# A change to a kernel

A Trainium2 kernel in raw Bass. Each change is traced through the code before it is run; then its result is given, and at the end why.

## The inputs

From the reference program:

~~~python
D_MODEL = 1024
BATCH = 1
SEQ = 256
DEPTH = 4
N_MIXERS = 3
N_A = (DEPTH + 2) // 3
N_B = (DEPTH + 1) // 3
N_C = DEPTH // 3
N_HEADS = 16
HEAD_DIM = D_MODEL // N_HEADS
D_FF = ((8 * D_MODEL // 3 + 127) // 128) * 128
ROPE_THETA = 500000.0
ROT_DIM = HEAD_DIM // 4
Q_BLOCK = 128
EPS = 1e-6
NEG = -1e30
MOBA_BLOCK = 256
MOBA_TOPK = 3
MOBA_Q_CHUNK = 32
MLA_Q_RANK = 384
MLA_KV_RANK = 256
MLA_NOPE = 64
MLA_ROPE = 32
MLA_V = 64
MLA_IN = MLA_Q_RANK + MLA_KV_RANK + MLA_ROPE
DEPTH_2 = 2
HEAD_DIM_2 = 64
DA_HEADS = 4
DA_QK = HEAD_DIM_2
DA_V = 2 * HEAD_DIM_2
DA_WIDTH = DA_HEADS * DA_V
ROT_DIM_2 = HEAD_DIM_2 // 4
SC_WIDTH = 256
SC_GROUPS = 4
CONV_W = 3
GLA_HEADS = 4
GLA_DK = 32
GLA_DV = 64
GLA_KW = GLA_HEADS * GLA_DK
GLA_VW = GLA_HEADS * GLA_DV
GLA_GATE_RANK = 16
GLA_GATE_TEMP = 16.0
GLA_CHUNK = 64
MIX_WIDTH = DA_WIDTH + SC_WIDTH + GLA_VW
IN_WIDTH = 3088
PEER_HEADS = 8
PEER_NKEYS = 128
PEER_EXPERTS = PEER_NKEYS * PEER_NKEYS
PEER_HALF = 128
PEER_TOPK = 16
def setup_inputs(seed=0):
    out = dict(first_inputs(seed))
    for name, value in second_inputs(seed + 1).items():
        if name != "x":
            out[name + "_2"] = value
    return out
def setup_inputs(seed=0):
    import zlib
    import numpy as np
    out = dict(_drawn_inputs(seed))
    spreads = {}
    factors = {'mla_q_norm': 8.0,
     'mla_kv_norm': 5.017,
     'diff_norm_2': 4.348,
     'gla_b_gate_2': 2.971,
     'gla_norm_2': 6.99,
     'norm_ffn_2': 7.541}
    for name, (base, spread) in spreads.items():
        noise = np.random.default_rng([zlib.crc32(name.encode()), seed]).standard_normal(out[name].shape)
        drawn = base * np.exp(spread * noise) if base else spread * noise
        out[name] = __import__('jax').numpy.asarray(drawn.astype(out[name].dtype))
    for name, factor in factors.items():
        out[name] = (out[name] * factor).astype(out[name].dtype)
    return out
~~~

## The kernel

This version passes the check below. Parts that the changes do not touch are left out, as marked.

~~~python
import math
from contextlib import ExitStack
import numpy as np
import concourse.bass as bass
from concourse import mybir
# ... lines 6 to 11 stand in the diff
P = 128
D = 1024
TOK = 256
TT = TOK // P
KT = D // P
HEADS = 16
HD = D // HEADS
DEPTH, DEPTH2 = 4, 2
D_FF = ((8 * D // 3 + 127) // 128) * 128
FFN_STEP = 256
FFN_STEPS = D_FF // FFN_STEP
# ... lines 23 to 35 left out
PK_HEADS, NKEYS, TOPK = 8, 128, 16
EXPERTS = NKEYS * NKEYS
PICKS = PK_HEADS * TOPK
# ... lines 39 to 44 stand in the diff
NFREQ = 32
class Phase:
    def __init__(self, kind, i=None, j=None, which=None, gain=None, last=None):
        self.kind, self.i, self.j, self.which, self.gain, self.last = kind, i, j, which, gain, last
def panels_of(kind):
# ... lines 50 to 60 left out
        return [(512 * i, 512, "T") for i in range(4)]
# ... lines 62 to 96 stand in the diff
                   Phase("norm", gain=("norm_ffn_2", i)), Phase("peer", i=i)]
    phases.append(Phase("norm_final", gain=("norm_final_2", None), last=True))
    total = {}
    for n, ph in enumerate(phases):
        ph.n = n
        ph.at = dict(total)
# ... lines 103 to 105 left out
def build(nc, A, out, stop=None):
    phases = plan()[:stop]
    ctx = ExitStack()
    with ctx:
        def sb(name, shape, dt=F32):
            return ctx.enter_context(nc.sbuf_tensor(name, shape, dt))
        def sem(name):
            return ctx.enter_context(nc.semaphore(name))
        wide_ring = sb("wide_ring", [P, GSLOTS, KT, GCOLS])
        deep_ring = sb("deep_ring", [P, DSLOTS, DROWS // P, D])
        row_ring = wide_ring[:].rearrange("p a b c -> p (a b c)").rearrange("p (n d) -> p n d", d=D)
        resid = sb("resid", [P, TT, D])
# ... lines 118 to 123 stand in the diff
            assert at + n <= 18432, (at, shape)
            v = arena[:, at:at + n]
            names = " ".join("abcd"[:len(shape)])
            if len(shape) == 1:
# ... lines 128 to 135 stand in the diff
        core_c = cut(CORE + 1536, 2, TRI)
# ... lines 137 to 215 left out
        bank = [ctx.enter_context(nc.psum_tensor(f"bank{i}", [P, 512], F32)) for i in range(8)]
        acc = [[bank[0], bank[1]], [bank[2], bank[3]]]
        work = bank[4:8]
        S = {name: sem(name) for name in (
            "square_sum",
            "mean_square",
# ... lines 222 to 229 stand in the diff
            "deep",
            "resid",
# ... lines 232 to 266 left out
        wide_in = [sem(f"wide_in{i}") for i in range(GSLOTS)]
        deep_in = [sem(f"deep_in{i}") for i in range(DSLOTS)]
        gain_in = [sem(f"gain_in{i}") for i in range(2)]
        row_in = [sem(f"row_in{i}") for i in range(ROWSLOTS)]
        def seen(count):
            return max(count, 0)
        class Chain:
            def __init__(self, eng, name):
                self.eng, self.name, self.n = eng, name, 0
            def __call__(self, ins):
# ... lines 277 to 282 stand in the diff
            def of(kind, w, kt, src):
# ... lines 284 to 307 left out
        m2_out_groups = ([[m2_od[:, t, c * P:(c + 1) * P] for c in (2 * g, 2 * g + 1)
                           for t in range(TT)] for g in range(2)]
# ... lines 310 to 316 stand in the diff
                return P, mo_T[:, 2 * g:2 * g + 2].rearrange("p c t -> p (c t)"), 512
# ... lines 318 to 327 left out
            return P, pk_keysT[:, g], P
# ... lines 329 to 335 stand in the diff
                src = work[n % 4][0:parts, 0:cols]
                if len(dst.shape) == 3:
                    src = src.rearrange("p (a b) -> p a b", a=dst.shape[1])
                op(dst, src).then_inc(S[name], 1)
        wide_dmas, n = [], [0] * GSLOTS
        for ph in phases:
# ... lines 342 to 353 left out
        def _(sp):
# ... lines 355 to 380 left out
                    def step(n, s):
                        load_wide(ph, (n, s), gate_up(n))
                        load_deep(ph, (n, s), down)
# ... lines 384 to 408 left out
            else:
                sp.wait_ge(S["resid"], last.at.get("resid", 0) + RAISES[last.kind].get("resid", 0))
                src = resid
            sp.dma_start(out[0].rearrange("(t p) d -> p t d", p=P), src[:]).then_inc(S["stored"], 16)
            sp.wait_ge(S["stored"], 16)
# ... lines 414 to 434 stand in the diff
                        t = ph.at["wide"] + 2 * k + j
                        pe.wait_ge(S["wide_read"], seen(t - 3))
# ... lines 437 to 447 left out
                        else:
                            for c in range(kt):
# ... lines 450 to 470 stand in the diff
                    ins.then_inc(S["turned"], 1)
            def norm(ph):
                for t in range(TT):
# ... lines 474 to 516 stand in the diff
                    if s:
# ... lines 518 to 577 left out
            def softmax_heads(ph, qk, v, o):
                for i in range(HEADS + 3):
# ... lines 580 to 585 left out
                    if i >= 6 and (i - 6) % 4 == 0:
                        pe.wait_ge(S["mixed_read"], seen(ph.at.get("mixed_read", 0) + i - 2))
                        out_product(ph, (i - 6) // 4, o)
            def block_attention(ph):
                wide_products(ph)
# ... lines 591 to 598 stand in the diff
                softmax_heads(ph, qk, mo_v, oT)
            def latent_attention(ph):
                wide_products(ph)
# ... lines 602 to 609 stand in the diff
            def parallel_mixer(ph):
# ... lines 611 to 613 left out
                pe.wait_ge(S["wide_read"], at["wide_read"] + 14)
# ... lines 615 to 636 left out
                for t in range(TT):
                    for h in range(GLA_HEADS):
                        o = bank[1][:, t * 256 + h * 64:t * 256 + h * 64 + 64]
                        for kt in range(t + 1):
                            ins = mm(o, m2_AT[:, 0 if t == 0 else 1 + kt, h],
                                     m2_gv[:, kt, h * 64:h * 64 + 64], start=kt == 0, stop=kt == t,
                                     skip_group_check=True)
# ... lines 644 to 651 stand in the diff
# ... lines 652 to 654 left out
                    if u >= 3 and u % 2 == 1:
# ... lines 656 to 661 left out
                        mm(o[:, P:256], w[:, P:TOK], v[:, 0], start=True, stop=False,
                           skip_group_check=True)
                        mm(o[:, P:256], w[:, TOK:TRI], v[:, 1], start=False, stop=True,
# ... lines 665 to 672 stand in the diff
            def product_keys(ph):
                wide_products(ph)
# ... lines 675 to 682 stand in the diff
                    for i in range(4):
                        c = 4 * g + i
                        ins = mm(work[n % 4][:, i * P:(i + 1) * P], pk_qT[:, c, t * P:(t + 1) * P],
                                 pk_keysT[:, c % 2], start=True, stop=True, skip_group_check=True)
# ... lines 687 to 693 stand in the diff
        def _(act):
            chain = Chain(act, "act_chain")
            A_ = nc.scalar.activation
            def move(dst, src):
# ... lines 698 to 717 left out
            def norm(ph):
                wait_resid(act, ph)
                for t in range(TT):
                    act.wait_ge(S["normed"], ph.at.get("normed", 0))
# ... lines 722 to 744 stand in the diff
                    if i < HEADS:
                        act.wait_ge(S["masked"], at.get("masked", 0) + i + 1)
                        act.wait_ge(S["softplus"], seen(at.get("softplus", 0) + i - 1))
# ... lines 748 to 764 left out
            def move_probs(ph, h):
                act.wait_ge(S["probs_T"], ph.at.get("probs_T", 0) + h + 1)
                act.wait_ge(S["mixed"], seen(ph.at.get("mixed", 0) + h - 1))
                A_(core_c[:, h % 2], work[2][:, 0:TRI], ACT.Copy).then_inc(S["weights"], 1)
            def softmax_heads(ph):
                for i in range(HEADS + 1):
                    if i < HEADS:
                        act.wait_ge(S["probs_T"], seen(ph.at.get("probs_T", 0) + i - 1))
                        soft_exp(ph, i)
# ... lines 774 to 783 stand in the diff
# ... lines 784 to 787 left out
                A_(l, l, ACT.Ln, bias=1.0).then_inc(S["decay_l"], 1)
# ... lines 789 to 794 left out
                for n in range(1, 2 * NSUB):
                    m = 15 * i + n
                    act.wait_ge(S["ks_in"], seen(m))
                    w = P if n <= NSUB else TOK
                    k = m2_ks[:, m % 4, 0:w]
                    A_(k, k, ACT.Exp, scale=-1.0).then_inc(S["ks_exp"], 1)
# ... lines 801 to 819 stand in the diff
                    A_(pk_S[:, t, 4 * g:4 * g + 4].rearrange("p c n -> p (c n)"), work[n % 4][:, :],
                       ACT.Copy).then_inc(S["key_scores_read"], 1)
                for t in range(TT):
                    act.wait_ge(S["gate_exp_in"], seen(2 * ph.i + t + 1))
                    g = pk_gate[:, t]
                    A_(g, g, ACT.Exp).then_inc(S["gate_exp"], 1)
                for t in range(TT):
                    act.wait_ge(S["dots_moved"], seen(16 * (2 * ph.i + t) + 8))
                    act.wait_ge(S["row_used"], ph.at.get("row_used", 0) + 256 * t)
                    A_(pk_coef, pk_dot, ACT.Gelu).then_inc(S["gelu"], 1)
            act.wait_ge(S["trig_in"], 1)
            A_(trig[:].rearrange("p a t f -> p (a t f)"),
               ang[:, 2:4].rearrange("p a t f -> p (a t f)"), ACT.Sin).then_inc(S["trig"], 1)
# ... lines 833 to 839 stand in the diff
        def _(dve):
            V = nc.vector
            chain = Chain(dve, "dve_chain")
            def move(dst, src):
# ... lines 844 to 893 left out
                        V.tensor_copy(dst, b[:, 0:n]).then_inc(S["wide_read"], 1)
            def norm(ph):
# ... lines 896 to 898 left out
                V.tensor_scalar(small[:, 2:4], small[:, 0:2], 1.0 / D, EPS, ALU.mult,
                                ALU.add).then_inc(S["mean_square"], 1)
                dve.wait_ge(S["rstd"], at.get("rstd", 0) + 1)
                dve.wait_ge(gain_in[gslot], 16 * (at.get("gains", 0) // 2 + 1))
                to_resid = ph.kind == "norm_final" and not ph.last
                for t in range(TT):
                    V.scalar_tensor_tensor(out=(resid if to_resid else xn)[:, t], in0=resid[:, t],
# ... lines 906 to 912 stand in the diff
                    for h in range(2):
                        r = resid[:, t, h * 512:(h + 1) * 512]
# ... lines 915 to 936 stand in the diff
                p0 = HD * (h % 2)
                V.tensor_copy(o[p0:p0 + HD, h // 2], work[3][p0:p0 + HD, (h % 2) * TOK:(h % 2 + 1) * TOK]
                              ).then_inc(S["mixed_read"], 1)
            def stick_breaking(ph):
# ... lines 941 to 1005 left out
            def block_attention(ph):
                take_wide(ph)
                dve.wait_ge(S["wide_read"], ph.at["wide_read"] + 12)
                for t in range(TT):
                    x = mo_qk[:, t].rearrange("p (h d) -> p h d", d=HD)[:, :, 0:16]
                    ins = rotate(x, t, 8, FREQ_AT[0], mo_tmp)
# ... lines 1012 to 1018 stand in the diff
                                ALU.add).then_inc(S["mean_square"], 1)
            def latent_norms(ph):
                dve.wait_ge(S["wide_read"], ph.at["wide_read"] + 4)
# ... lines 1022 to 1030 left out
                dve.wait_ge(S["rstd"], ph.at["rstd"] + 1)
                for t in range(TT):
# ... lines 1033 to 1035 left out
                                               in1=mla_gain[:, a:b], op0=ALU.mult, op1=ALU.mult)
# ... lines 1037 to 1043 stand in the diff
                for t in range(TT):
                    r = ml_c[:, t, Q_RANK + KV_RANK:].unsqueeze(1).to_broadcast([P, HEADS, ROPE])
                    ins = V.tensor_copy(ml_k[:, t, :, 64:MLA_QK], r)
                ins.then_inc(S["rotated"], 1)
                for t in range(TT):
                    ins = rotate(ml_q[:, t, :, 64:MLA_QK], t, 16, FREQ_AT[1], ml_T[:, 0:2].rearrange(
                        "p a b -> p (a b)"))
# ... lines 1051 to 1057 stand in the diff
                take_wide(ph)
                dve.wait_ge(S["wide_read"], at["wide_read"] + 14)
# ... lines 1060 to 1161 left out
                for t in range(TT):
                    x = m2_qk[:, t].rearrange("p (h d) -> p h d", d=64)[:, :, 0:16]
                    ins = rotate(x, t, 8, FREQ_AT[2], m2_tmp.rearrange("p a b -> p (a b)"))
# ... lines 1165 to 1171 stand in the diff
                    if 1 <= u <= 2 * DA_HEADS:
# ... lines 1173 to 1200 left out
                V.tensor_scalar(small[:, 40:48], small[:, 32:40], 1.0 / DA_V, EPS, ALU.mult,
                                ALU.add).then_inc(S["mean_square"], 1)
                dve.wait_ge(S["rstd"], at["rstd"] + 2)
                keep = 1.0 - (0.8 - 0.6 * math.exp(-0.3 * i))
                chain(V.tensor_scalar(small[:, 48:56], small[:, 48:56], keep, None, ALU.mult))
                chain(V.tensor_tensor(o8, o8, small[:, 48:56].unsqueeze(2).to_broadcast([P, 8, DA_V]),
# ... lines 1207 to 1213 stand in the diff
                V.max_index(idx[:, 0:8], vals[:, 0:8], src)
# ... lines 1215 to 1217 left out
            def pick(ph, t):
# ... lines 1219 to 1249 left out
                dve.wait_ge(S["gate_exp"], seen(2 * ph.i + t + 1))
                chain(V.tensor_reduce(pk_den, g, AX, ALU.add))
                chain(V.reciprocal(pk_den, pk_den))
                chain(V.tensor_tensor(g, g, pk_den.unsqueeze(2).to_broadcast([P, PK_HEADS, TOPK]),
# ... lines 1254 to 1260 stand in the diff
                for t in range(TT):
                    with dve.Fori(0, PICKS // BURST) as r:
# ... lines 1263 to 1327 left out
            for i in range(DEPTH2):
                chain(V.tensor_tensor(minus_lam[:, i:i + 1], small[:, 25 + 2 * i:26 + 2 * i],
                                      small[:, 24 + 2 * i:25 + 2 * i], ALU.subtract))
                chain(V.tensor_scalar(minus_lam[:, i:i + 1], minus_lam[:, i:i + 1],
# ... lines 1332 to 1338 stand in the diff
        def _(pool):
            G = nc.gpsimd
            chain = Chain(pool, "pool_chain")
            def load_gain(ph):
                name, i = ph.gain
# ... lines 1344 to 1350 stand in the diff
                chain(G.affine_select(out=m, in_=m, pattern=pattern, compare_op=op, fill=fill,
# ... lines 1352 to 1381 left out
                G.tensor_tensor(dst, src, minus_half[:, 0:src.shape[1]], ALU.pow).then_inc(S["rstd"], 1)
            def gather(ph):
# ... lines 1384 to 1387 left out
                for t in range(TT):
                    pool.wait_ge(S["picked"], seen(2 * ph.i + t + 1))
                    for m in range(2):
# ... lines 1391 to 1412 left out
                        else:
                            with pool.Fori(0, PICKS // BURST // 2) as r:
# ... lines 1415 to 1421 stand in the diff
                        load_gain(norms[k + 1])
# ... lines 1423 to 1451 left out
~~~

## The check

Each version is built for the chip and then run in the instruction-level simulator with its race detector on. The run must end, and the outputs must be finite and agree with the reference within bounds. A version can fail by a data race, a semaphore race, a deadlock, NaN or inf, wrong values, a read of memory that it has not written, or a refusal by the build. The simulator fills memory that was never written with NaN and refuses most reads of bytes that still belong to an earlier tile. The race detector takes semaphore waits and drains, with what follows from them, as order. Queue order serves between TensorE's matmuls and transposes, except in the row-tile case below; on another engine it does not order a compute instruction's write after an earlier compute instruction's read, whatever the distance. It also counts as data races, when nothing orders them, two engines on one PSUM bank and 32-partition quadrant, reads included; two matmuls from different row tiles of one tiling mode into one bank and quadrant; and two Pool instructions in which different Q7 cores both read or both write the same 16 partitions, the cores being counted from each operand's start partition. A wait on an engine's compute instruction covers its earlier compute instructions. Most reads of SBUF or PSUM bytes last written under another tensor's name are refused, padding included.

## Change 1, to the kernel above

~~~diff
--- before.py
+++ after.py
@@ -6,6 +6,7 @@
 F32 = mybir.dt.float32
 U32 = mybir.dt.uint32
 I32 = mybir.dt.int32
+F32R = mybir.dt.float32r
 ALU = mybir.AluOpType
 ACT = mybir.ActivationFunctionType
 AX = mybir.AxisListType.X
@@ -39,6 +40,7 @@
 GSLOTS, GCOLS = 4, 512
 DSLOTS, DROWS = 2, 256
 ROWSLOTS = GSLOTS * KT * GCOLS // D
+NORMS = ("norm", "norm_ffn", "norm_final")
 BURST = 16
 FREQS = [16, ROPE, 16]
 FREQ_AT = [0, 8, 24]
@@ -62,35 +64,38 @@
     return [(0, 512, "rows"), (512, 512, "rows"), (1024, 512, "rows"), (1536, 512, "T"),
             (2048, 512, "T"), (2560, 512, "rows"), (3072, GLA_RANK, "narrow")]
 RAISES = {
-    "norm": dict(square_sum=2, mean_square=1, rstd=1, normed=2, turned=4, turned_act=2,
-                 turned_dve=2, gains=1),
+    "norm": dict(square_sum=2, mean_square=1, rstd=1, normed=2, turned=4, moved_even=2,
+                 moved_odd=2, gains=1),
+    "norm_ffn": dict(square_sum=2, mean_square=1, rstd=1, normed=2, turned=4, moved_even=2,
+                     moved_odd=2, gains=1, x_hi=4),
     "norm_final": dict(square_sum=2, mean_square=1, rstd=1, normed=2, gains=1),
     "ffn": dict(wide=2 * FFN_STEPS, wide_read=2 * FFN_STEPS, silu=2 * FFN_STEPS,
-                deep=FFN_STEPS, resid=4),
+                gated=2 * FFN_STEPS, hid_hi=2 * FFN_STEPS, deep=FFN_STEPS, resid=4, wide_hi=2 * FFN_STEPS,
+                wide_lo=2 * FFN_STEPS, deep_hi=FFN_STEPS, deep_lo=FFN_STEPS),
     "sb": dict(wide=12, wide_read=12, deep=4, resid=4, scores=HEADS, masked=HEADS, log1p=HEADS,
                softplus=HEADS, tail=HEADS, tail_read=HEADS, weights=HEADS, mixed=HEADS,
                mixed_read=HEADS),
-    "moba": dict(wide=12, wide_read=12, deep=4, resid=4, rotated=1, turned=8, turned_act=4,
-                 turned_dve=4, scores=HEADS, masked=HEADS, row_max=HEADS, exps=HEADS,
+    "moba": dict(wide=12, wide_read=12, deep=4, resid=4, rotated=1, turned=8, moved_even=4,
+                 moved_odd=4, scores=HEADS, masked=HEADS, row_max=HEADS, exps=HEADS,
                  probs=HEADS, probs_T=HEADS, weights=HEADS, mixed=HEADS, mixed_read=HEADS),
     "mla": dict(wide=18, wide_read=18, deep=4, resid=4, rotated=3, mean_square=1, rstd=1,
-                turned=20, turned_act=10, turned_dve=10,
+                turned=20, moved_even=10, moved_odd=10,
                 scores=HEADS, masked=HEADS, row_max=HEADS, exps=HEADS,
                 probs=HEADS, probs_T=HEADS, weights=HEADS, mixed=HEADS, mixed_read=HEADS),
     "mix2": dict(wide=14, wide_read=14, deep=4, resid=4, rotated=2, mean_square=2, rstd=2,
-                 turned=8, turned_act=4, turned_dve=4,
+                 turned=8, moved_even=4, moved_odd=4,
                  scores=8, masked=8, row_max=8, exps=8, probs=8, probs_T=4, weights=4,
                  mixed=4, mixed_read=4),
-    "peer": dict(wide=8, wide_read=8, turned=2, turned_act=1, turned_dve=1, key_scores=8,
+    "peer": dict(wide=8, wide_read=8, turned=2, moved_even=1, moved_odd=1, key_scores=8,
                  key_scores_read=8, row_used=4 * PICKS),
 }
 def plan():
     phases = []
     for i in range(DEPTH):
-        phases += [Phase("norm", gain=("norm_ffn1", i)), Phase("ffn", which=1, i=i),
+        phases += [Phase("norm_ffn", gain=("norm_ffn1", i)), Phase("ffn", which=1, i=i),
                    Phase("norm", gain=("norm_mix", i)),
                    Phase(("sb", "moba", "mla")[i % 3], i=i, j=i // 3),
-                   Phase("norm", gain=("norm_ffn2", i)), Phase("ffn", which=2, i=i)]
+                   Phase("norm_ffn", gain=("norm_ffn2", i)), Phase("ffn", which=2, i=i)]
     phases.append(Phase("norm_final", gain=("final_norm", None), last=False))
     for i in range(DEPTH2):
         phases += [Phase("norm", gain=("norm_mix_2", i)), Phase("mix2", i=i),
@@ -118,6 +123,14 @@
         xn = sb("xn", [P, TT, D])
         xT = sb("xT", [P, KT, TOK])
         gains = sb("gains", [P, 2, D])
+        with ExitStack() as ffn_stage:
+            def split(name, shape):
+                return [ffn_stage.enter_context(nc.sbuf_tensor(f"{name}_{part}", shape, F32R))
+                        for part in ("hi", "lo")]
+            wide_hi, wide_lo = split("wide", [P, 2, KT, 2, P])
+            deep_hi, deep_lo = split("deep", [P, DROWS // P, D])
+            x_hi, x_lo = split("x", [P, KT, TOK])
+            hid_hi, hid_lo = split("hid", [P, 4, TOK])
         arena = sb("arena", [P, 18432])
         def cut(at, *shape):
             n = int(np.prod(shape))
@@ -128,8 +141,8 @@
                 return v
             return v.rearrange(f"p ({names}) -> p {names}",
                                **{x: s for x, s in zip("abcd", shape)})
-        hidden = cut(0, 4, TOK)
-        silu_buf = cut(1024, 2, TOK)
+        silu_buf = xn[:, 0, 0:2 * TOK].rearrange("p (b t) -> p b t", b=2)
+        hidden = xn[:, 0, 2 * TOK:4 * TOK].rearrange("p (b t) -> p b t", b=2)
         CORE = 16128
         core_a = cut(CORE, 2, TRI)
         core_b = cut(CORE + 768, 2, TRI)
@@ -222,8 +235,14 @@
             "rstd",
             "normed",
             "turned",
-            "turned_act",
-            "turned_dve",
+            "moved_even",
+            "moved_odd",
+            "x_hi",
+            "wide_hi",
+            "wide_lo",
+            "deep_hi",
+            "deep_lo",
+            "gated", "hid_hi",
             "wide",
             "wide_read",
             "silu",
@@ -277,6 +296,9 @@
                 self.n += 1
                 ins.then_inc(S[self.name], 1)
                 self.eng.wait_ge(S[self.name], self.n)
+        def halves(panel):
+            v = panel.rearrange("p k (u j m) -> p k u j m", u=2, j=2)
+            return [v[:, :, :, j] for j in range(2)]
         def ds(at, n):
             return bass.ds(at, n)
         def panels(ph):
@@ -310,7 +332,7 @@
                          + [[m2_og[:, t, c * P:(c + 1) * P] for t in range(TT)] for c in range(2)])
         pk_groups = [[pk_keys[:, m]] for m in range(2)]
         def turned_to(ph, g):
-            if ph.kind == "norm":
+            if ph.kind in ("norm", "norm_ffn"):
                 t, half = g // 2, g % 2
                 return P, xT[:, 4 * half:4 * half + 4, t * P:(t + 1) * P], 512
             if ph.kind == "moba":
@@ -329,7 +351,7 @@
         def move_turned(eng, ph, groups, op, name):
             for g in groups:
                 n = ph.at.get("turned", 0) + g
-                if n % 2 != (0 if name == "turned_act" else 1):
+                if n % 2 != (0 if name == "moved_even" else 1):
                     continue
                 parts, dst, cols = turned_to(ph, g)
                 eng.wait_ge(S["turned"], seen(n + 1))
@@ -414,21 +436,21 @@
         @block.tensor
         def _(pe):
             mm = nc.tensor.matmul
-            def await_wide(ph, k, r=None):
+            def await_wide(ph, k):
                 g = ph.at.get("wide", 0) // 2 + k
                 need = 16 * wide_dmas[g]
-                pe.wait_ge(wide_in[g % GSLOTS], need if r is None else r * 32 + need)
-            def await_deep(ph, k, r=None):
+                pe.wait_ge(wide_in[g % GSLOTS], need)
+            def await_deep(ph, k):
                 d = ph.at.get("deep", 0) + k
                 need = 16 * (d // DSLOTS + 1)
-                pe.wait_ge(deep_in[d % DSLOTS], need if r is None else r * 32 + need)
+                pe.wait_ge(deep_in[d % DSLOTS], need)
             def wide_products(ph):
                 for k, (_, kt, src, c0, n, layout) in enumerate(panels(ph)):
                     if ph.kind == "mla" and k == 2:
                         pe.wait_ge(S["rotated"], ph.at["rotated"] + 1)
                         turn_groups(ph, 0, ml_c_groups)
-                        pe.wait_ge(S["turned_act"], ph.at["turned_act"] + 2)
-                        pe.wait_ge(S["turned_dve"], ph.at["turned_dve"] + 2)
+                        pe.wait_ge(S["moved_even"], ph.at["moved_even"] + 2)
+                        pe.wait_ge(S["moved_odd"], ph.at["moved_odd"] + 2)
                     slot = (ph.at["wide"] // 2 + k) % GSLOTS
                     await_wide(ph, k)
                     for j in range(2):
@@ -450,21 +472,21 @@
                                 ins = mm(b[0:n, 0:P], w[:, c, 0:n], src[:, c, j * P:(j + 1) * P],
                                          start=c == 0, stop=c == kt - 1)
                         ins.then_inc(S["wide"], 1)
-            def deep_product(ph, k, last, lhs, r=None):
-                await_deep(ph, k, r)
+            def deep_product(ph, k, last, lhs):
+                await_deep(ph, k)
                 w = deep_ring[:, (ph.at.get("deep", 0) + k) % DSLOTS]
                 for c in range(2):
                     for t in range(TT):
                         for h in range(2):
                             ins = mm(acc[t][h][:, :], lhs(c)[:, t * P:(t + 1) * P],
                                      w[:, c, h * 512:(h + 1) * 512],
-                                     start=k == 0 and c == 0 and r is None,
+                                     start=k == 0 and c == 0,
                                      stop=last and c == 1, skip_group_check=True)
                 ins.then_inc(S["deep"], 1)
             def turn_groups(ph, first, groups):
                 for g, tiles in enumerate(groups):
                     n = ph.at["turned"] + first + g
-                    pe.wait_ge(S["turned_act" if n % 2 == 0 else "turned_dve"], seen((n - 4) // 2 + 1))
+                    pe.wait_ge(S["moved_even" if n % 2 == 0 else "moved_odd"], seen((n - 4) // 2 + 1))
                     for i, src in enumerate(tiles):
                         ins = nc.tensor.transpose(work[n % 4][0:src.shape[1], i * P:(i + 1) * P],
                                                   src, ident[:])
@@ -474,43 +496,52 @@
                     pe.wait_ge(S["normed"], ph.at.get("normed", 0) + t + 1)
                     for half in range(2):
                         g = ph.at.get("turned", 0) + 2 * t + half
-                        pe.wait_ge(S["turned_act" if g % 2 == 0 else "turned_dve"], seen((g - 4) // 2 + 1))
+                        pe.wait_ge(S["moved_even" if g % 2 == 0 else "moved_odd"], seen((g - 4) // 2 + 1))
                         for i in range(4):
                             c = 4 * half + i
                             ins = nc.tensor.transpose(work[g % 4][:, i * P:(i + 1) * P],
                                                       xn[:, t, c * P:(c + 1) * P], ident[:])
                         ins.then_inc(S["turned"], 1)
-                pe.wait_ge(S["turned_act"], ph.at.get("turned_act", 0) + 2)
-                pe.wait_ge(S["turned_dve"], ph.at.get("turned_dve", 0) + 2)
+                pe.wait_ge(S["moved_even"], ph.at.get("moved_even", 0) + 2)
+                pe.wait_ge(S["moved_odd"], ph.at.get("moved_odd", 0) + 2)
             def ffn(ph):
+                at = ph.at
+                def split_mm(o, w, x, start, stop):
+                    mm(o, w[0], x[0], start=start, stop=False, skip_group_check=True)
+                    mm(o, w[0], x[1], start=False, stop=False, skip_group_check=True)
+                    return mm(o, w[1], x[0], start=False, stop=stop, skip_group_check=True)
                 def gate_up(s, r=None):
-                    await_wide(ph, s, r)
-                    w = wide_ring[:, (ph.at.get("wide", 0) // 2 + s) % GSLOTS]
                     for j in range(2):
-                        t = ph.at.get("wide", 0) + 2 * s + j
+                        n = at.get("wide_lo", 0) + 2 * s + j + 1
+                        pe.wait_ge(S["wide_lo"], n if r is None else r * 8 + n)
+                        t = at.get("wide", 0) + 2 * s + j
                         if r is None:
                             pe.wait_ge(S["wide_read"], seen(t - 3))
                         else:
                             pe.wait_ge(S["wide_read"], r * 8 + (t - 3))
                         for u in range(2):
-                            for c in range(KT):
-                                m = u * FFN_STEP + j * P
-                                ins = mm(work[t % 4][:, u * TOK:(u + 1) * TOK], w[:, c, m:m + P],
-                                         xT[:, c, :], start=c == 0, stop=c == KT - 1)
+                            for k in range(KT):
+                                ins = split_mm(work[t % 4][:, u * TOK:(u + 1) * TOK],
+                                               [w[:, j, k, u] for w in (wide_hi, wide_lo)],
+                                               [x[:, k] for x in (x_hi, x_lo)],
+                                               k == 0, k == KT - 1)
                         ins.then_inc(S["wide"], 1)
                 def down(s, r=None):
-                    need = ph.at.get("wide", 0) + 2 * (s + 1)
+                    need = at.get("wide", 0) + 2 * (s + 1)
                     pe.wait_ge(S["wide_read"], need if r is None else r * 8 + need)
-                    t0 = ph.at.get("wide", 0) + 2 * s
-                    await_deep(ph, s, r)
-                    w = deep_ring[:, (ph.at.get("deep", 0) + s) % DSLOTS]
+                    need = at.get("deep_lo", 0) + s + 1
+                    pe.wait_ge(S["deep_lo"], need if r is None else r * 4 + need)
+                    t0 = at.get("wide", 0) + 2 * s
                     for c in range(2):
                         for t in range(TT):
                             for h in range(2):
-                                ins = mm(acc[t][h][:, :], hidden[:, (t0 + c) % 4, t * P:(t + 1) * P],
-                                         w[:, c, h * 512:(h + 1) * 512],
-                                         start=s == 0 and c == 0 and r is None,
-                                         stop=s == FFN_STEPS - 1 and c == 1, skip_group_check=True)
+                                ins = split_mm(acc[t][h][:, :],
+                                               [x[:, (t0 + c) % 4, t * P:(t + 1) * P]
+                                                for x in (hid_hi, hid_lo)],
+                                               [w[:, c, h * 512:(h + 1) * 512]
+                                                for w in (deep_hi, deep_lo)],
+                                               s == 0 and c == 0 and r is None,
+                                               s == FFN_STEPS - 1 and c == 1)
                     ins.then_inc(S["deep"], 1)
                 for s in range(3):
                     gate_up(s)
@@ -591,8 +622,8 @@
                 pe.wait_ge(S["rotated"], ph.at.get("rotated", 0) + 1)
                 pe.wait_ge(S["wide_read"], ph.at["wide_read"] + 12)
                 turn_groups(ph, 0, mo_groups)
-                pe.wait_ge(S["turned_act"], ph.at["turned_act"] + 4)
-                pe.wait_ge(S["turned_dve"], ph.at["turned_dve"] + 4)
+                pe.wait_ge(S["moved_even"], ph.at["moved_even"] + 4)
+                pe.wait_ge(S["moved_odd"], ph.at["moved_odd"] + 4)
                 def qk(h):
                     p0, c = HD * (h % 2), h // 2
                     return mo_T[p0:p0 + HD, c], mo_T[p0:p0 + HD, KT + c]
@@ -602,8 +633,8 @@
                 pe.wait_ge(S["rotated"], ph.at["rotated"] + 3)
                 pe.wait_ge(S["wide_read"], ph.at["wide_read"] + 18)
                 turn_groups(ph, 4, ml_groups)
-                pe.wait_ge(S["turned_act"], ph.at["turned_act"] + 10)
-                pe.wait_ge(S["turned_dve"], ph.at["turned_dve"] + 10)
+                pe.wait_ge(S["moved_even"], ph.at["moved_even"] + 10)
+                pe.wait_ge(S["moved_odd"], ph.at["moved_odd"] + 10)
                 def qk(h):
                     return ml_T[0:MLA_QK, h, 0:TOK], ml_T[0:MLA_QK, h, TOK:2 * TOK]
                 softmax_heads(ph, qk, ml_v, ml_oT)
@@ -644,8 +675,8 @@
                 ins.then_inc(S["gla_mm"], 1)
                 pe.wait_ge(S["rotated"], at["rotated"] + 1)
                 turn_groups(ph, 0, m2_qk_groups)
-                pe.wait_ge(S["turned_act"], at["turned_act"] + 2)
-                pe.wait_ge(S["turned_dve"], at["turned_dve"] + 2)
+                pe.wait_ge(S["moved_even"], at["moved_even"] + 2)
+                pe.wait_ge(S["moved_odd"], at["moved_odd"] + 2)
                 for u in range(2 * DA_HEADS + 3):
                     if u < 2 * DA_HEADS:
                         p0, c = 64 * (u % 2), u // 2
@@ -665,8 +696,8 @@
                            skip_group_check=True).then_inc(S["mixed"], 1)
                 pe.wait_ge(S["rotated"], at["rotated"] + 2)
                 turn_groups(ph, 4, m2_out_groups)
-                pe.wait_ge(S["turned_act"], at["turned_act"] + 4)
-                pe.wait_ge(S["turned_dve"], at["turned_dve"] + 4)
+                pe.wait_ge(S["moved_even"], at["moved_even"] + 4)
+                pe.wait_ge(S["moved_odd"], at["moved_odd"] + 4)
                 pe.wait_ge(S["conv_done"], i + 1)
                 for k in range(4):
                     out_product(ph, k, m2_mixT)
@@ -675,8 +706,8 @@
                 pe.wait_ge(S["keys_in"], 32 * (ph.i + 1))
                 pe.wait_ge(S["wide_read"], ph.at["wide_read"] + 8)
                 turn_groups(ph, 0, pk_groups)
-                pe.wait_ge(S["turned_act"], ph.at["turned_act"] + 1)
-                pe.wait_ge(S["turned_dve"], ph.at["turned_dve"] + 1)
+                pe.wait_ge(S["moved_even"], ph.at["moved_even"] + 1)
+                pe.wait_ge(S["moved_odd"], ph.at["moved_odd"] + 1)
                 for n in range(8):
                     t, g = n // 4, n % 4
                     pe.wait_ge(S["key_scores_read"], seen(8 * ph.i + n - 3 if n > 3 else 0))
@@ -687,7 +718,7 @@
                     ins.then_inc(S["key_scores"], 1)
             pe.wait_ge(S["consts"], 1)
             for ph in phases:
-                {"norm": norm, "norm_final": lambda ph: None, "ffn": ffn, "sb": stick_breaking,
+                {"norm": norm, "norm_ffn": norm, "norm_final": lambda ph: None, "ffn": ffn, "sb": stick_breaking,
                  "moba": block_attention, "mla": latent_attention, "mix2": parallel_mixer,
                  "peer": product_keys}[ph.kind](ph)
         @block.scalar
@@ -722,23 +753,63 @@
                     A_(xn[:, t], resid[:, t], ACT.Square,
                        accum_out=small[:, t:t + 1]).then_inc(S["square_sum"], 1)
                 if ph.kind == "norm":
-                    move_turned(act, ph, range(4), move, "turned_act")
+                    move_turned(act, ph, range(4), move, "moved_even")
+                elif ph.kind == "norm_ffn":
+                    ffn_phase = phases[ph.n + 1] if ph.n + 1 < len(phases) else None
+                    if ffn_phase:
+                        wide_half(ffn_phase, 0, 0)
+                        wide_half(ffn_phase, 0, 1)
+                    for g in range(4):
+                        n = ph.at.get("turned", 0) + g
+                        act.wait_ge(S["turned"], n + 1)
+                        t, half = g // 2, g % 2
+                        A_(x_hi[:, 4 * half:4 * half + 4, t * P:(t + 1) * P],
+                           work[n % 4][:, :].rearrange("p (a b) -> p a b", a=4),
+                           ACT.Copy).then_inc(S["x_hi"], 1)
+            def wide_half(ph, s, j, r=None):
+                g = ph.at.get("wide", 0) // 2 + s
+                need = 16 * wide_dmas[g]
+                act.wait_ge(wide_in[g % GSLOTS], need if r is None else r * 32 + need)
+                need = ph.at.get("wide", 0) + 2 * (s - 1) + j + 1
+                if r is None:
+                    act.wait_ge(S["wide"], seen(need))
+                else:
+                    act.wait_ge(S["wide"], r * 8 + need)
+                A_(wide_hi[:, j], halves(wide_ring[:, g % GSLOTS])[j],
+                   ACT.Copy).then_inc(S["wide_hi"], 1)
             def ffn(ph):
-                def silu(n, b, r=None):
-                    at = ph.at.get("wide", 0)
+                at = ph.at
+                def silu(s, j, r=None):
+                    n = at.get("wide", 0) + 2 * s + j
                     if r is None:
-                        act.wait_ge(S["wide"], seen(at + n + 1))
-                        act.wait_ge(S["wide_read"], seen(at + n - 1))
+                        act.wait_ge(S["wide"], n + 1)
+                        act.wait_ge(S["wide_read"], seen(n - 1))
                     else:
-                        act.wait_ge(S["wide"], r * 4 + (at + n + 1))
-                        act.wait_ge(S["wide_read"], r * 4 + (at + n - 1))
-                    A_(silu_buf[:, (at + n) % 2], work[(at + n) % 4][:, 0:TOK],
-                       ACT.Silu).then_inc(S["silu"], 1)
-                for n in range(6):
-                    silu(n, 0)
-                with act.Fori(0, 4) as r:
-                    for n in range(6, 10):
-                        silu(n, 0, r)
+                        act.wait_ge(S["wide"], r * 8 + (n + 1))
+                        act.wait_ge(S["wide_read"], r * 8 + (n - 1))
+                    A_(silu_buf[:, n % 2], work[n % 4][:, 0:TOK], ACT.Silu).then_inc(S["silu"], 1)
+                def deep_panel(s, r=None):
+                    d = at.get("deep", 0) + s
+                    need = 16 * (d // DSLOTS + 1)
+                    act.wait_ge(deep_in[d % DSLOTS], need if r is None else r * 32 + need)
+                    if r is None:
+                        act.wait_ge(S["deep"], d)
+                    else:
+                        act.wait_ge(S["deep"], r * 4 + d)
+                    A_(deep_hi[:], deep_ring[:, d % DSLOTS], ACT.Copy).then_inc(S["deep_hi"], 1)
+                def step(s, r=None):
+                    for j in range(2):
+                        silu(s - 1, j, r)
+                        wide_half(ph, s, j, r)
+                    deep_panel(s - 1, r)
+                step(1)
+                step(2)
+                with act.Fori(0, 2) as r:
+                    for s in range(3, 7):
+                        step(s, r)
+                silu(FFN_STEPS - 1, 0)
+                silu(FFN_STEPS - 1, 1)
+                deep_panel(FFN_STEPS - 1)
             def stick_breaking(ph):
                 at = ph.at
                 for i in range(HEADS + 1):
@@ -774,10 +845,10 @@
                     if i >= 1:
                         move_probs(ph, i - 1)
             def block_attention(ph):
-                move_turned(act, ph, range(8), move, "turned_act")
+                move_turned(act, ph, range(8), move, "moved_even")
                 softmax_heads(ph)
             def latent_attention(ph):
-                move_turned(act, ph, range(20), move, "turned_act")
+                move_turned(act, ph, range(20), move, "moved_even")
                 softmax_heads(ph)
             def parallel_mixer(ph):
                 i = ph.i
@@ -801,19 +872,19 @@
                 act.wait_ge(S["wide_read"], ph.at["wide_read"] + 14)
                 A_(m2_tmp[:, 0].rearrange("p (t n) -> p t n", t=TT), m2_gv[:, :, 256:512],
                    ACT.Silu).then_inc(S["out_gate"], 1)
-                move_turned(act, ph, range(4), move, "turned_act")
+                move_turned(act, ph, range(4), move, "moved_even")
                 for u in range(2 * DA_HEADS + 1):
                     if u < 2 * DA_HEADS:
                         act.wait_ge(S["probs_T"], seen(ph.at.get("probs_T", 0) + u // 2))
                         soft_exp(ph, u)
                     if u >= 2 and u % 2 == 0:
                         move_probs(ph, u // 2 - 1)
-                move_turned(act, ph, range(4, 8), move, "turned_act")
+                move_turned(act, ph, range(4, 8), move, "moved_even")
             def product_keys(ph):
                 act.wait_ge(S["normed"], ph.at["normed"])
                 act.dma_start(pk_keys[:, 0], A["peer_keys1_2"][ph.i]).then_inc(S["keys_in"], 16)
                 act.dma_start(pk_keys[:, 1], A["peer_keys2_2"][ph.i]).then_inc(S["keys_in"], 16)
-                move_turned(act, ph, range(2), move, "turned_act")
+                move_turned(act, ph, range(2), move, "moved_even")
                 for n in range(8):
                     act.wait_ge(S["key_scores"], seen(8 * ph.i + n + 1))
                     t, g = n // 4, n % 4
@@ -833,7 +904,7 @@
             act.wait_ge(S["lam_in"], 1)
             A_(small[:, 24:28], small[:, 20:24], ACT.Exp).then_inc(S["lam_exp"], 1)
             for ph in phases:
-                {"norm": norm, "norm_final": norm, "ffn": ffn, "sb": stick_breaking,
+                {"norm": norm, "norm_ffn": norm, "norm_final": norm, "ffn": ffn, "sb": stick_breaking,
                  "moba": block_attention, "mla": latent_attention, "mix2": parallel_mixer,
                  "peer": product_keys}[ph.kind](ph)
         @block.vector
@@ -906,7 +977,16 @@
                                            scalar=small[:, 4 + t:5 + t], in1=gains[:, gslot],
                                            op0=ALU.mult, op1=ALU.mult).then_inc(S["normed"], 1)
                 if ph.kind == "norm":
-                    move_turned(dve, ph, range(4), move, "turned_dve")
+                    move_turned(dve, ph, range(4), move, "moved_odd")
+                elif ph.kind == "norm_ffn":
+                    for g in range(4):
+                        n = at.get("turned", 0) + g
+                        dve.wait_ge(S["x_hi"], at.get("x_hi", 0) + g + 1)
+                        t, half = g // 2, g % 2
+                        hi, lo = (x[:, 4 * half:4 * half + 4, t * P:(t + 1) * P] for x in (x_hi, x_lo))
+                        V.tensor_tensor(lo, work[n % 4][:, :].rearrange("p (a b) -> p a b", a=4),
+                                        hi.bitcast(F32), ALU.subtract
+                                        ).then_inc(S["moved_odd" if n % 2 else "moved_even"], 1)
             def add_deep(ph, n, scale):
                 dve.wait_ge(S["deep"], ph.at.get("deep", 0) + n)
                 for t in range(TT):
@@ -915,22 +995,57 @@
                         V.scalar_tensor_tensor(out=r, in0=acc[t][h][:, :], scalar=scale, in1=r,
                                                op0=ALU.mult, op1=ALU.add).then_inc(S["resid"], 1)
             def ffn(ph):
-                def gated(n, r=None):
-                    at, d = ph.at.get("wide", 0), ph.at.get("deep", 0)
-                    k = ph.at.get("silu", 0) + n + 1
+                at = ph.at
+                def gated(s, j, r=None):
+                    n = at.get("wide", 0) + 2 * s + j
+                    silus, d = at.get("silu", 0) + 2 * s + j + 1, at.get("deep", 0) + s - 1
                     if r is None:
-                        dve.wait_ge(S["silu"], seen(k))
-                        dve.wait_ge(S["deep"], seen(d + n // 2 - 1))
+                        dve.wait_ge(S["silu"], silus)
+                        dve.wait_ge(S["deep"], seen(d))
                     else:
-                        dve.wait_ge(S["silu"], r * 4 + k)
-                        dve.wait_ge(S["deep"], r * 2 + (d + n // 2 - 1))
-                    V.tensor_tensor(hidden[:, (at + n) % 4], work[(at + n) % 4][:, TOK:2 * TOK],
-                                    silu_buf[:, (at + n) % 2], ALU.mult).then_inc(S["wide_read"], 1)
-                for n in range(6):
-                    gated(n)
-                with dve.Fori(0, 4) as r:
-                    for n in range(6, 10):
-                        gated(n, r)
+                        dve.wait_ge(S["silu"], r * 8 + silus)
+                        dve.wait_ge(S["deep"], r * 4 + d)
+                    V.tensor_tensor(hidden[:, n % 2], work[n % 4][:, TOK:2 * TOK], silu_buf[:, n % 2],
+                                    ALU.mult).then_inc(S["gated"], 1)
+                    need = at.get("gated", 0) + 2 * s + j + 1
+                    dve.wait_ge(S["gated"], need if r is None else r * 8 + need)
+                    V.tensor_copy(hid_hi[:, n % 4], hidden[:, n % 2]).then_inc(S["hid_hi"], 1)
+                def gated_rest(s, j, r=None):
+                    n = at.get("wide", 0) + 2 * s + j
+                    need = at.get("hid_hi", 0) + 2 * s + j + 1
+                    dve.wait_ge(S["hid_hi"], need if r is None else r * 8 + need)
+                    V.tensor_tensor(hid_lo[:, n % 4], hidden[:, n % 2], hid_hi[:, n % 4].bitcast(F32),
+                                    ALU.subtract).then_inc(S["wide_read"], 1)
+                def wide_half(s, j, r=None):
+                    need = at.get("wide_hi", 0) + 2 * s + j + 1
+                    dve.wait_ge(S["wide_hi"], need if r is None else r * 8 + need)
+                    slot = (at.get("wide", 0) // 2 + s) % GSLOTS
+                    V.tensor_tensor(wide_lo[:, j], halves(wide_ring[:, slot])[j],
+                                    wide_hi[:, j].bitcast(F32), ALU.subtract
+                                    ).then_inc(S["wide_lo"], 1)
+                def deep_panel(s, r=None):
+                    need = at.get("deep_hi", 0) + s + 1
+                    dve.wait_ge(S["deep_hi"], need if r is None else r * 4 + need)
+                    slot = (at.get("deep", 0) + s) % DSLOTS
+                    V.tensor_tensor(deep_lo[:], deep_ring[:, slot], deep_hi[:].bitcast(F32),
+                                    ALU.subtract).then_inc(S["deep_lo"], 1)
+                def step(s, r=None):
+                    for j in range(2):
+                        gated(s - 1, j, r)
+                        wide_half(s, j, r)
+                        gated_rest(s - 1, j, r)
+                    deep_panel(s - 1, r)
+                wide_half(0, 0)
+                wide_half(0, 1)
+                step(1)
+                step(2)
+                with dve.Fori(0, 2) as r:
+                    for s in range(3, 7):
+                        step(s, r)
+                for j in range(2):
+                    gated(FFN_STEPS - 1, j)
+                    gated_rest(FFN_STEPS - 1, j)
+                deep_panel(FFN_STEPS - 1)
                 add_deep(ph, FFN_STEPS, 0.5)
             def mixed_out(ph, h, o):
                 dve.wait_ge(S["mixed"], ph.at.get("mixed", 0) + h + 1)
@@ -1012,7 +1127,7 @@
                     if t == 0:
                         chain(ins)
                 ins.then_inc(S["rotated"], 1)
-                move_turned(dve, ph, range(8), move, "turned_dve")
+                move_turned(dve, ph, range(8), move, "moved_odd")
                 softmax_heads(ph, HD ** -0.5, oT)
             def rms_scales(ph, k, n, width, name_at):
                 V.tensor_scalar(small[:, 48:48 + n], small[:, 32:32 + n], 1.0 / width, EPS, ALU.mult,
@@ -1037,7 +1152,7 @@
                     r = ml_c[:, t, Q_RANK + KV_RANK:].unsqueeze(1)
                     chain(rotate(r, t, 16, FREQ_AT[1], ml_k[:, 1, 0:4].rearrange("p h d -> p (h d)")))
                 V.tensor_copy(small[:, 60:61], small[:, 52:53]).then_inc(S["rotated"], 1)
-                move_turned(dve, ph, range(4), move, "turned_dve")
+                move_turned(dve, ph, range(4), move, "moved_odd")
             def latent_attention(ph):
                 take_wide(ph)
                 dve.wait_ge(S["wide_read"], ph.at["wide_read"] + 18)
@@ -1051,7 +1166,7 @@
                     if t == 0:
                         chain(ins)
                 ins.then_inc(S["rotated"], 1)
-                move_turned(dve, ph, range(4, 20), move, "turned_dve")
+                move_turned(dve, ph, range(4, 20), move, "moved_odd")
                 softmax_heads(ph, MLA_QK ** -0.5, ml_oT)
             def parallel_mixer(ph):
                 i, at = ph.i, ph.at
@@ -1165,7 +1280,7 @@
                     if t == 0:
                         chain(ins)
                 ins.then_inc(S["rotated"], 1)
-                move_turned(dve, ph, range(4), move, "turned_dve")
+                move_turned(dve, ph, range(4), move, "moved_odd")
                 for u in range(2 * DA_HEADS + 3):
                     if u < 2 * DA_HEADS:
                         soft_mask(ph, u, 64 ** -0.5)
@@ -1207,7 +1322,7 @@
                                       ALU.mult))
                 V.tensor_tensor(o8, o8, diff_gain[:, i].unsqueeze(1).to_broadcast([P, 8, DA_V]),
                                 ALU.mult).then_inc(S["rotated"], 1)
-                move_turned(dve, ph, range(4, 8), move, "turned_dve")
+                move_turned(dve, ph, range(4, 8), move, "moved_odd")
                 add_deep(ph, 4, 1.0)
             def top16(vals, idx, src):
                 chain(V.max(vals[:, 0:8], src))
@@ -1254,7 +1369,7 @@
                                       ALU.mult))
             def product_keys(ph):
                 take_wide(ph)
-                move_turned(dve, ph, range(2), move, "turned_dve")
+                move_turned(dve, ph, range(2), move, "moved_odd")
                 for t in range(TT):
                     pick(ph, t)
                 used = ph.at.get("row_used", 0)
@@ -1332,7 +1447,7 @@
                                       -(0.8 - 0.6 * math.exp(-0.3 * i)), None, ALU.add))
             dve.wait_ge(S["trig"], 1)
             for ph in phases:
-                {"norm": norm, "norm_final": norm, "ffn": ffn, "sb": stick_breaking,
+                {"norm": norm, "norm_ffn": norm, "norm_final": norm, "ffn": ffn, "sb": stick_breaking,
                  "moba": block_attention, "mla": latent_attention, "mix2": parallel_mixer,
                  "peer": product_keys}[ph.kind](ph)
         @block.gpsimd
@@ -1344,7 +1459,7 @@
                 g = ph.at.get("gains", 0)
                 src = A[name] if i is None else A[name][i]
                 pool.dma_start(gains[:, g % 2], src.partition_broadcast(P)).then_inc(gain_in[g % 2], 16)
-            norms = [ph for ph in phases if ph.kind in ("norm", "norm_final")]
+            norms = [ph for ph in phases if ph.kind in NORMS]
             for ph in norms[:2]:
                 load_gain(ph)
             def select(m, pattern, op, fill, base, cm):
@@ -1415,7 +1530,7 @@
                                 for parity in range(2):
                                     burst(r, parity, False)
             for ph in phases:
-                if ph.kind in ("norm", "norm_final"):
+                if ph.kind in NORMS:
                     power(ph, 0, small[:, 4:6], small[:, 2:4])
                     k = norms.index(ph)
                     if k >= 1 and k + 1 < len(norms):
~~~

### Trace

1. The hunks in order.
- Header: `F32R`, `NORMS`.
- `RAISES`: new kind `norm_ffn` with `x_hi=4`; `ffn` gains `gated`, `hid_hi`, `wide_hi`, `wide_lo` (22 each) and `deep_hi`, `deep_lo` (11 each); `turned_act`/`turned_dve` become `moved_even`/`moved_odd`. `plan()` uses the new kind before each ffn.
- `build`: eight F32R tensors in an `ExitStack` closed before `arena`. `silu_buf` and `hidden` move to `xn[:, 0]`. New semaphores, helper `halves`, `turned_to`.
- PE: `await_*` and `deep_product` lose `r`. `gate_up` and `down` use three split products.
- ACT: `norm_ffn` writes `wide_hi` step 0 and `x_hi`; `ffn` becomes silu, wide_half, deep_panel.
- DVE: writes `x_lo`, `hid_hi`, `hid_lo`, `wide_lo`, `deep_lo`.
- Pool: kind tests use `NORMS`. Dispatch tables gain the kind.

2. Space. Floats per partition: wide 2 × 4096 = 8192, deep 2 × 2048 = 4096, x 2 × 2048 = 4096, hid 2 × 1024 = 2048. The sum is 18432, exactly `arena`, which is allocated after the stack is closed, so the bytes are shared and the footprint does not grow. `silu_buf` is floats 0:512 and `hidden` 512:1024 of `xn[:, 0]`, whose row is 1024. Fits.

3. Does sharing with `arena` race on entry to an ffn? The first writer is ACT `wide_half(ffn_phase, 0, 0)` in `norm`, after `wait_resid(act, ph)`. The last resid increments of a mixer come from DVE `add_deep`, which waited for `deep`, the last PE product. PE reads and earlier DVE reads of the arena are covered. DVE first writes there after `x_hi`, which follows the same ACT wait. On exit, resid again follows the last PE read of `hid_*` and `deep_*`, and mixer writes follow the norm. Closed for printed users. Whether a start-up scratch such as `ang` lies in the arena is in left-out lines. If it did, ACT's `Sin` read would stand before ACT's first `wide_hi` write without a wait on `trig`. Nothing printed shows that placement.

4. Stale names. Each ffn buffer is written in its own phase: `x_hi` for all four groups, `wide_*` per half, `deep_*` whole, `hid_*` per slot. Reads of `hi.bitcast(F32)` stay under the same tensor. The mixer buffers overlay each other in one arena, so their contents are largely rewritten per phase. Any once-only constant there would be in left-out lines.

5. The norm. Group g uses bank `work[n % 4]`. ACT waits `turned >= n + 1`, reads it and raises `x_hi`; DVE waits `x_hi >= at + g + 1` and reads the same bank. These two reads of one bank are therefore ordered, as the Trainium skill's PSUM page requires for two engines on one bank and quadrant. DVE then raises `moved_even` or `moved_odd`, two each, matching `RAISES`. PE waits for both at `at + 2` before `gate_up` writes the work banks or reads `x_*`.

6. Do two engines raising `moved_even` make a semaphore race? ACT's raises of an earlier phase precede its `x_hi` raises, which DVE waits for. ACT's later raises follow `turned` from a PE that has waited for DVE's counts. Ordered. The turned counts 4, 8, 20, 8, 2 are all even, so parity holds.

7. Loop counts. D_FF = 2816, so `FFN_STEPS` = 11. ACT and DVE run `step(1)`, `step(2)`, then 2 × 4 steps (3..6, 7..10), then the tail for step 10. Halves 0..10, silus 0..10 and deep panels 0..10 are each made once: 22, 22 and 11. Each trip raises half-step counts by 8 and deep by 4. Slots `n % 4`, `g % 4`, `d % 2` are unchanged by 8, 4 and 4. Ring waits use `r * 32`: two DMAs per wide slot, or two loads of one DMA per deep slot.

8. `wide_hi[:, j]` reuse. At s = 1, j = 0, ACT waits `wide >= at + 1`, which is `gate_up(0)` half 0 done. At s = 0 the targets are at − 1 and at, already past or clamped. PE waited for `wide_lo`, so DVE's read of `wide_hi` is finished too. At s = 9 (r = 1, static 5): 8 + at + 9 = at + 17, half 16 done. Closed. DVE writes `wide_lo` after `wide_hi`, so the same chain covers it.

9. `deep_hi` reuse: `deep_panel(s)` waits `deep >= at + s`, meaning `down(s - 1)` is complete. PE waits for `deep_lo` at + s + 1. The ring is released only after PE's product, which follows both split reads. DVE reads the ring after ACT's wait on the DMA, joined by `wide_hi` or `deep_hi`.

10. `hidden` and hid slots. `gated(s, j)` waits silu, and silu(n) waited `wide_read >= n - 1`, which is `gated_rest(n - 2)` done. That frees `silu_buf[n % 2]` and `hidden[n % 2]`, the earlier `hid_hi` copy included. The fresh reads are guarded by waits on `gated` and `hid_hi`; the Vector page of the Trainium skill says a DRAIN does not make same-engine read-after-write safe, and these waits supply the order. `hid_*[n % 4]` reuse needs `down(s - 2)`; `deep >= at + s - 1` gives exactly that. The first silu over `xn` waits for `wide`, after all transposes on PE.

11. Deadlock? Step 3: `gate_up(3)` needs `wide_lo` for 3, made in DVE `step(3)` after `gated(2)`, which needs silu(2) and `down(0)`. PE prints `gate_up(s)` for three steps with a body under `if s:`. The rest of the loop is left out. If it issues `down(s - 1)` after `gate_up(s)`, `down(1)` precedes `gate_up(3)` and needs only DVE `step(2)`. ACT `deep_panel(2)` waits `down(1)` after giving `wide_hi` of 3. No cycle. The ACT prefetch in the norm needs only SP loads whose slots were freed by the previous phase.

12. Legality and values. `halves` splits column u·256 + j·128 + m, the removed `m` index; k and u have strides 512 and 256. Each DVE instruction has at most one PSUM input. All F32R operands of the products are written as F32R. hi·hi + hi·lo + lo·hi loses only the small lo·lo term. `start` is on the first product only; the u = 1 start clears bits after the u = 0 group is finished, so no sum is overwritten.

13. Kind tests. The printed dispatches and the Pool lists know `norm_ffn`. The `wide_dmas` builder and the SP code are left out, so nothing can be said of them.

14. Weighing. No printed line gives a fault. The riskiest new access is ACT's early write of `wide_hi` over the arena, closed by `wait_resid(act, ph)`; the residue is start-up placement and unprinted kind tests. The forecast is a pass.

Verdict before the run: it passes the check (chance of passing: 75 in 100).

### Result

The version passed the check.

## Why change 1 passed

A near version failed with a data race:

~~~text
RaceCondition: Single-core race (core 0)
READ(xn) without proper synchronization with prior op WRITE(xn) which is DVE instruction #70, but this READ is only synchronized with DVE instructions through #68.
Prior Instruction I-14518 : DVE TensorTensor wait:S[deep]>=0 out=[dt.float32@xn_set+512:[[2048, 128], [1, 256]]] in=[dt.float32@bank4_set+256:[[512, 128], [1, 256]], dt.float32@xn_set:[[2048, 128], [1, 256]]] op=AluOpType.mult 
Current Instruction I-14519 : DVE TensorCopy out=[dt.float32r@hid_hi_set:[[1024, 128], [1, 256]]] in=[dt.float32@xn_set+512:[[2048, 128], [1, 256]]] 
~~~

From that version to this one (the hunks that bear on the fault; 6 others are left out):

~~~diff
--- before.py
+++ after.py
@@ -71,5 +71,5 @@
     "norm_final": dict(square_sum=2, mean_square=1, rstd=1, normed=2, gains=1),
     "ffn": dict(wide=2 * FFN_STEPS, wide_read=2 * FFN_STEPS, silu=2 * FFN_STEPS,
-                deep=FFN_STEPS, resid=4, front=FFN_STEPS, wide_hi=2 * FFN_STEPS,
+                gated=2 * FFN_STEPS, hid_hi=2 * FFN_STEPS, deep=FFN_STEPS, resid=4, wide_hi=2 * FFN_STEPS,
                 wide_lo=2 * FFN_STEPS, deep_hi=FFN_STEPS, deep_lo=FFN_STEPS),
     "sb": dict(wide=12, wide_read=12, deep=4, resid=4, scores=HEADS, masked=HEADS, log1p=HEADS,
@@ -243,5 +243,5 @@
             "deep_hi",
             "deep_lo",
-            "front",
+            "gated", "hid_hi",
             "wide",
             "wide_read",
@@ -1000,26 +997,30 @@
             def ffn(ph):
                 at = ph.at
-                def gated(s, r=None):
-                    for j in range(2):
-                        n = at.get("wide", 0) + 2 * s + j
-                        silus, d = at.get("silu", 0) + 2 * s + j + 1, at.get("deep", 0) + s - 1
-                        h = hidden[:, n % 2]
-                        if r is None:
-                            dve.wait_ge(S["silu"], silus)
-                            dve.wait_ge(S["deep"], seen(d))
-                        else:
-                            dve.wait_ge(S["silu"], r * 8 + silus)
-                            dve.wait_ge(S["deep"], r * 4 + d)
-                        same(V.tensor_tensor(h, work[n % 4][:, TOK:2 * TOK], silu_buf[:, n % 2],
-                                             ALU.mult))
-                        same(V.tensor_copy(hid_hi[:, n % 4], h))
-                        V.tensor_tensor(hid_lo[:, n % 4], h, hid_hi[:, n % 4].bitcast(F32),
-                                        ALU.subtract).then_inc(S["wide_read"], 1)
-                def wide_half(s, half, r=None):
-                    need = at.get("wide_hi", 0) + 2 * s + half + 1
+                def gated(s, j, r=None):
+                    n = at.get("wide", 0) + 2 * s + j
+                    silus, d = at.get("silu", 0) + 2 * s + j + 1, at.get("deep", 0) + s - 1
+                    if r is None:
+                        dve.wait_ge(S["silu"], silus)
+                        dve.wait_ge(S["deep"], seen(d))
+                    else:
+                        dve.wait_ge(S["silu"], r * 8 + silus)
+                        dve.wait_ge(S["deep"], r * 4 + d)
+                    V.tensor_tensor(hidden[:, n % 2], work[n % 4][:, TOK:2 * TOK], silu_buf[:, n % 2],
+                                    ALU.mult).then_inc(S["gated"], 1)
+                    need = at.get("gated", 0) + 2 * s + j + 1
+                    dve.wait_ge(S["gated"], need if r is None else r * 8 + need)
+                    V.tensor_copy(hid_hi[:, n % 4], hidden[:, n % 2]).then_inc(S["hid_hi"], 1)
+                def gated_rest(s, j, r=None):
+                    n = at.get("wide", 0) + 2 * s + j
+                    need = at.get("hid_hi", 0) + 2 * s + j + 1
+                    dve.wait_ge(S["hid_hi"], need if r is None else r * 8 + need)
+                    V.tensor_tensor(hid_lo[:, n % 4], hidden[:, n % 2], hid_hi[:, n % 4].bitcast(F32),
+                                    ALU.subtract).then_inc(S["wide_read"], 1)
+                def wide_half(s, j, r=None):
+                    need = at.get("wide_hi", 0) + 2 * s + j + 1
                     dve.wait_ge(S["wide_hi"], need if r is None else r * 8 + need)
                     slot = (at.get("wide", 0) // 2 + s) % GSLOTS
-                    V.tensor_tensor(wide_lo[:, half], wide_ring[:, slot, half * 4:half * 4 + 4],
-                                    wide_hi[:, half].bitcast(F32), ALU.subtract
+                    V.tensor_tensor(wide_lo[:, j], halves(wide_ring[:, slot])[j],
+                                    wide_hi[:, j].bitcast(F32), ALU.subtract
                                     ).then_inc(S["wide_lo"], 1)
                 def deep_panel(s, r=None):
@@ -1029,10 +1030,9 @@
                     V.tensor_tensor(deep_lo[:], deep_ring[:, slot], deep_hi[:].bitcast(F32),
                                     ALU.subtract).then_inc(S["deep_lo"], 1)
-                def same(ins):
-                    return ins
                 def step(s, r=None):
-                    wide_half(s, 0, r)
-                    gated(s - 1, r)
-                    wide_half(s, 1, r)
+                    for j in range(2):
+                        gated(s - 1, j, r)
+                        wide_half(s, j, r)
+                        gated_rest(s - 1, j, r)
                     deep_panel(s - 1, r)
                 wide_half(0, 0)
@@ -1043,5 +1043,7 @@
                     for s in range(3, 7):
                         step(s, r)
-                gated(FFN_STEPS - 1)
+                for j in range(2):
+                    gated(FFN_STEPS - 1, j)
+                    gated_rest(FFN_STEPS - 1, j)
                 deep_panel(FFN_STEPS - 1)
                 add_deep(ph, FFN_STEPS, 0.5)
~~~

The most fragile place is DVE's chain through `hidden`, which now lies in `xn`. `gated` writes `hidden[:, n % 2]`, a copy reads it into `hid_hi`, and `gated_rest` reads both.

In this version the product ends with `.then_inc(S["gated"], 1)`, and `dve.wait_ge(S["gated"], ...)` with target `at + 2 * s + j + 1` stands before the copy. The copy raises `hid_hi`, and `gated_rest` waits for it before the subtraction. `RAISES` counts both as `2 * FFN_STEPS` = 22, and each loop trip adds 8, matching `r * 8`.

The near version wrapped the product and the copy in `same`, whose body is only `return ins`. These two had no increment, and no wait stood between either of them and its reader. Its message names exactly this pair: the TensorTensor I-14518 writes `xn_set+512`, the TensorCopy I-14519 reads it, while DVE is synchronized only through #68 and the writer is #70. The offset 512 is where `hidden` starts.

The deciding rule is in the message, and the Trainium skill's VectorE page agrees: the DRAIN does not make a same-engine read-after-write safe.

Reuse two halves later also holds. `silu` waits `wide_read >= n - 1`, so `gated_rest` of half n − 2 is done before `hidden[:, n % 2]` is rewritten. The `deep` wait frees the `hid_hi` and `hid_lo` slots. The simulator pass proves nothing about the chip.

The trace in hindsight. The forecast was right. Step 10 decided it: it names the waits on `gated` and `hid_hi` as the order for DVE's fresh reads, which is what the near version lacked. The sums recount: 8192 + 4096 + 4096 + 2048 = 18432, 11 steps, 22 halves, and `wide` target at + 17 for s = 9.

Parts of steps 3 (start-up scratch, `wait_resid`), 4 ("largely rewritten per phase"), 9 (ring release), 11 (the rest of PE's loop) and 13 (the SP code) rested on left-out lines. The pass settles those doubts for the simulator: no stale-name read, race or deadlock was met there.

To carry over. When an elementwise step is split into several VectorE instructions that pass a value through SBUF, check that each producer, or a later VectorE compute instruction before the reader, raises a semaphore and that the next reader waits for that count, loop term included, or that an explicit drain stands between them, or that the order follows from other waits and drains (as through another engine that has waited for that count); a wrapper's name is no evidence that it waits.
